# Reordering the last two attention-query projections around the final retention gate projection in the even layer

A Trainium2 kernel in Tile, reviewed for correctness before it was run.

## The reference

~~~python
import math
import jax, jax.numpy as jnp
from jax import lax
import numpy as np
D_MODEL = 1024
BATCH = 1
SEQ = 1024
DEPTH = 2
DEC_BATCH = 8
DEC_SEQ = 1
PAST_LEN = 512
PAGE_SIZE = 128
RET_HEADS = 4
RET_DIM = 128
RET_W = RET_HEADS * RET_DIM
ATT_HEADS = 4
ATT_DIM = 128
ATT_W = ATT_HEADS * ATT_DIM
IDX_HEADS = 4
IDX_DIM = 64
TOPK_MAX = 256
Q_BLOCK = 128
RET_CHUNK = 128
GDN_HEADS = 8
GDN_DIM = 128
GDN_W = GDN_HEADS * GDN_DIM
CONV_W = 4
GDN_CHUNK = 64
D_FF = 4 * D_MODEL
ROPE_THETA = 10000.0
KV_ROW = 2 * ATT_DIM + IDX_DIM
EVEN_SPLITS = (RET_W, RET_W, RET_W, RET_W, ATT_W, ATT_DIM, ATT_DIM, IDX_HEADS * IDX_DIM, IDX_DIM, IDX_HEADS)
EVEN_IN = sum(EVEN_SPLITS)
ODD_SPLITS = (3 * GDN_W, GDN_W, GDN_HEADS, GDN_HEADS)
ODD_IN = sum(ODD_SPLITS)
N_EVEN = (DEPTH + 1) // 2
N_ODD = DEPTH // 2
DEEPNORM_ALPHA = (2 * DEPTH) ** 0.25
DEEPNORM_BETA = (8 * DEPTH) ** -0.25
NEG_INF = -1e30
LN_EPS = 1e-5
kernel_name = 'hybrid_retention_dsa_gdn_decoder_step'
def split_cols(a, sizes):
    out, start = [], 0
    for s in sizes:
        out.append(a[..., start:start + s])
        start += s
    return out
def pick_chunk(length, chunk):
    return chunk if length % chunk == 0 else length
def layer_norm(x, g, b):
    xf = x.astype(jnp.float32)
    mu = xf.mean(-1, keepdims=True)
    var = jnp.square(xf - mu).mean(-1, keepdims=True)
    return ((xf - mu) * lax.rsqrt(var + LN_EPS) * g.astype(jnp.float32) + b.astype(jnp.float32)).astype(x.dtype)
def head_norm(x, g):
    xf = x.astype(jnp.float32)
    mu = xf.mean(-1, keepdims=True)
    var = jnp.square(xf - mu).mean(-1, keepdims=True)
    return ((xf - mu) * lax.rsqrt(var + LN_EPS) * g.astype(jnp.float32)).astype(x.dtype)
def rms_norm(x, g):
    xf = x.astype(jnp.float32)
    return xf * lax.rsqrt(jnp.square(xf).mean(-1, keepdims=True) + LN_EPS) * g.astype(jnp.float32)
def l2_norm(x):
    xf = x.astype(jnp.float32)
    return xf * lax.rsqrt(jnp.square(xf).sum(-1, keepdims=True) + 1e-6)
def rope(x, pos):
    d = x.shape[-1]
    inv = ROPE_THETA ** (-jnp.arange(0, d, 2, dtype=jnp.float32) / d)
    ang = pos.astype(jnp.float32)[:, None] * inv[None, :]
    shape = (pos.shape[0],) + (1,) * (x.ndim - 3) + (d // 2,)
    cos, sin = jnp.cos(ang).reshape(shape), jnp.sin(ang).reshape(shape)
    xf = x.astype(jnp.float32)
    x1, x2 = xf[..., : d // 2], xf[..., d // 2:]
    return jnp.concatenate([x1 * cos - x2 * sin, x2 * cos + x1 * sin], -1).astype(x.dtype)
def retention_log_decay():
    return jnp.log(1.0 - 2.0 ** (-5.0 - jnp.arange(RET_HEADS, dtype=jnp.float32)))
def retention_chunked(q, k, v, s0, chunk):
    f32 = jnp.float32
    B, L, H, _ = q.shape
    Dv = v.shape[-1]
    n = L // chunk
    blk = lambda a: jnp.moveaxis(a.astype(f32).reshape(B, n, chunk, H, a.shape[-1]), 1, 0)
    qc, kc, vc = blk(q), blk(k), blk(v)
    lg = retention_log_decay()
    i = jnp.arange(chunk, dtype=f32)
    rel = i[:, None] - i[None, :]
    causal = rel >= 0
    dmat = jnp.where(causal, jnp.exp(lg[:, None, None] * jnp.where(causal, rel, 0.0)), 0.0)
    qdec = jnp.exp(lg[None, :] * (i[:, None] + 1.0))
    kdec = jnp.exp(lg[None, :] * (chunk - 1.0 - i[:, None]))
    cdec = jnp.exp(lg * chunk)
    o_intra = jnp.einsum('nbhij,nbjhe->nbihe', jnp.einsum('nbihd,nbjhd->nbhij', qc, kc) * dmat, vc)
    def step(s, inp):
        qi, ki, vi = inp
        o = jnp.einsum('bihd,bhde->bihe', qi * qdec[None, :, :, None], s)
        s = s * cdec[None, :, None, None] + jnp.einsum('bjhd,bjhe->bhde', ki * kdec[None, :, :, None], vi)
        return s, o
    s, o_inter = lax.scan(step, s0.astype(f32), (qc, kc, vc))
    o = jnp.moveaxis(o_intra + o_inter, 0, 1).reshape(B, L, H, Dv)
    return o, s
def gated_delta_chunked(q, k, v, g, beta, s0, chunk):
    f32 = jnp.float32
    B, L, H, _ = q.shape
    Dv = v.shape[-1]
    n = L // chunk
    blk4 = lambda a: a.astype(f32).reshape(B, n, chunk, H, a.shape[-1]).transpose(1, 0, 3, 2, 4)
    blk3 = lambda a: a.astype(f32).reshape(B, n, chunk, H).transpose(1, 0, 3, 2)
    qc, kc, vc = blk4(q), blk4(k), blk4(v)
    gc = jnp.cumsum(blk3(g), axis=-1)
    bc = blk3(beta)
    i = jnp.arange(chunk)
    tri = i[:, None] >= i[None, :]
    strict = i[:, None] > i[None, :]
    diff = gc[..., :, None] - gc[..., None, :]
    gam = jnp.where(tri, jnp.exp(jnp.where(tri, diff, 0.0)), 0.0)
    kb = kc * bc[..., None]
    m = jnp.where(strict, jnp.einsum('nbhid,nbhjd->nbhij', kb, kc) * gam, 0.0)
    eye = jnp.eye(chunk, dtype=f32)
    t_inv = lax.linalg.triangular_solve(eye + m, jnp.broadcast_to(eye, m.shape), left_side=True, lower=True)
    u = jnp.einsum('nbhij,nbhje->nbhie', t_inv, vc * bc[..., None])
    w = jnp.einsum('nbhij,nbhjd->nbhid', t_inv, kb * jnp.exp(gc)[..., None])
    aqk = jnp.where(tri, jnp.einsum('nbhid,nbhjd->nbhij', qc, kc) * gam, 0.0)
    qg = qc * jnp.exp(gc)[..., None]
    kg = kc * jnp.exp(gc[..., -1:] - gc)[..., None]
    glast = jnp.exp(gc[..., -1])
    def step(s, inp):
        u_i, w_i, qg_i, kg_i, a_i, gl_i = inp
        v_new = u_i - jnp.einsum('bhcd,bhde->bhce', w_i, s)
        o = jnp.einsum('bhcd,bhde->bhce', qg_i, s) + jnp.einsum('bhij,bhje->bhie', a_i, v_new)
        s = s * gl_i[..., None, None] + jnp.einsum('bhcd,bhce->bhde', kg_i, v_new)
        return s, o
    s, o = lax.scan(step, s0.astype(f32), (u, w, qg, kg, aqk, glast))
    return o.transpose(1, 0, 3, 2, 4).reshape(B, L, H, Dv), s
def causal_conv_silu(x, w, buf):
    L = x.shape[1]
    xp = jnp.concatenate([buf.astype(x.dtype), x], axis=1)
    y = sum(xp[:, j:j + L] * w[j] for j in range(CONV_W))
    return jax.nn.silu(y), xp[:, L:]
def dsa_attend(q, qi, wi, qpos, k_all, v_all, ki_all, top_k):
    kpos = jnp.arange(k_all.shape[1])
    causal = kpos[None, :] <= qpos[:, None]
    rel = jax.nn.relu(jnp.einsum('bqhd,bkd->bqhk', qi, ki_all).astype(jnp.float32))
    score = jnp.einsum('bqhk,bqh->bqk', rel, wi.astype(jnp.float32)) * IDX_DIM ** -0.5
    score = jnp.where(causal[None], score, NEG_INF)
    _, idx = lax.top_k(score, top_k)
    valid = idx <= qpos[None, :, None]
    bidx = jnp.arange(k_all.shape[0])[:, None, None]
    k_sel, v_sel = k_all[bidx, idx], v_all[bidx, idx]
    logits = jnp.einsum('bqhd,bqkd->bqhk', q, k_sel).astype(jnp.float32) * ATT_DIM ** -0.5
    prob = jax.nn.softmax(jnp.where(valid[:, :, None, :], logits, NEG_INF), axis=-1)
    return jnp.einsum('bqhk,bqkd->bqhd', prob.astype(v_sel.dtype), v_sel)
def even_mixer(h, pos, kv_past, ret_s0, w_in, w_out, ret_gn, n_q_blocks):
    B, L, _ = h.shape
    rq, rk, rv, rg, aq, ak, av, iq, ik, iw = split_cols(h @ w_in, EVEN_SPLITS)
    rq = rope(rq.reshape(B, L, RET_HEADS, RET_DIM), pos)
    rk = rope(rk.reshape(B, L, RET_HEADS, RET_DIM), pos) * RET_DIM ** -0.5
    rv = rv.reshape(B, L, RET_HEADS, RET_DIM)
    ret_o, ret_s = retention_chunked(rq, rk, rv, ret_s0, pick_chunk(L, RET_CHUNK))
    ret_o = head_norm(ret_o.astype(h.dtype), ret_gn).reshape(B, L, RET_W) * jax.nn.silu(rg)
    aq = rope(aq.reshape(B, L, ATT_HEADS, ATT_DIM), pos)
    ak = rope(ak, pos)
    iq = rope(iq.reshape(B, L, IDX_HEADS, IDX_DIM), pos)
    ik = rope(ik, pos)
    iw = iw * IDX_HEADS ** -0.5
    new_kv = jnp.concatenate([ak, av, ik], -1)
    keys = new_kv if kv_past is None else jnp.concatenate([kv_past.astype(new_kv.dtype), new_kv], 1)
    k_all, v_all, ki_all = split_cols(keys, (ATT_DIM, ATT_DIM, IDX_DIM))
    top_k = min(TOPK_MAX, keys.shape[1] // 4)
    bs = L // n_q_blocks
    blocks = lambda a: jnp.moveaxis(a.reshape((B, n_q_blocks, bs) + a.shape[2:]), 1, 0)
    att = lax.map(lambda a: dsa_attend(a[0], a[1], a[2], a[3], k_all, v_all, ki_all, top_k),
                  (blocks(aq), blocks(iq), blocks(iw), pos.reshape(n_q_blocks, bs)))
    att = jnp.moveaxis(att, 0, 1).reshape(B, L, ATT_W)
    y = jnp.concatenate([ret_o, att], -1) @ w_out
    return y, ret_s, new_kv
def odd_mixer(h, ssm_s0, conv_buf, w_in, w_out, conv_w, a_log, dt_bias, gn):
    B, L, _ = h.shape
    qkv, z, a, b = split_cols(h @ w_in, ODD_SPLITS)
    qkv, new_buf = causal_conv_silu(qkv, conv_w, conv_buf)
    q, k, v = [t.reshape(B, L, GDN_HEADS, GDN_DIM) for t in split_cols(qkv, (GDN_W, GDN_W, GDN_W))]
    q = l2_norm(q) * GDN_DIM ** -0.5
    k = l2_norm(k)
    g = -jnp.exp(a_log.astype(jnp.float32)) * jax.nn.softplus(a.astype(jnp.float32) + dt_bias.astype(jnp.float32))
    beta = jax.nn.sigmoid(b.astype(jnp.float32))
    o, s = gated_delta_chunked(q, k, v, g, beta, ssm_s0, pick_chunk(L, GDN_CHUNK))
    o = rms_norm(o, gn) * jax.nn.silu(z.reshape(B, L, GDN_HEADS, GDN_DIM).astype(jnp.float32))
    y = o.reshape(B, L, GDN_W).astype(h.dtype) @ w_out
    return y, s, new_buf
def run_trunk(x, c, pos, kv_past, ret_s0, ssm_s0, conv_s0, n_q_blocks, p):
    kv_new, ret_new, ssm_new, conv_new = [], [], [], []
    sc = jax.nn.silu(c)
    for l in range(DEPTH):
        mod = (sc @ p['ada_w'][l] + p['ada_b'][l])[:, None, :]
        sh_m, sc_m, gt_m, sh_f, sc_f, gt_f = jnp.split(mod, 6, axis=-1)
        hm = x * (1.0 + sc_m) + sh_m
        if l % 2 == 0:
            i = l // 2
            y, s, kv = even_mixer(hm, pos, kv_past[i], ret_s0[i], p['even_w_in'][i], p['even_w_out'][i],
                                  p['ret_gn'][i], n_q_blocks)
            ret_new.append(s)
            kv_new.append(kv)
        else:
            j = l // 2
            y, s, buf = odd_mixer(hm, ssm_s0[j], conv_s0[j], p['odd_w_in'][j], p['odd_w_out'][j], p['odd_conv'][j],
                                  p['odd_a_log'][j], p['odd_dt_bias'][j], p['odd_gn'][j])
            ssm_new.append(s)
            conv_new.append(buf)
        x = layer_norm(DEEPNORM_ALPHA * x + (1.0 + gt_m) * y, p['ln_g'][l, 0], p['ln_b'][l, 0])
        hf = x * (1.0 + sc_f) + sh_f
        f = jnp.square(jax.nn.relu(hf @ p['mlp_up'][l])) @ p['mlp_down'][l]
        x = layer_norm(DEEPNORM_ALPHA * x + (1.0 + gt_f) * f, p['ln_g'][l, 1], p['ln_b'][l, 1])
    return x, jnp.stack(kv_new), jnp.stack(ret_new), jnp.stack(ssm_new), jnp.stack(conv_new)
def setup_inputs(seed: int = 0) -> dict:
    key = jax.random.key(seed)
    ks = jax.random.split(key, 26)
    f32 = jnp.float32
    n_pages = PAST_LEN // PAGE_SIZE
    n_pool = (DEC_BATCH * n_pages * 5) // 4
    nrm = lambda k, shape, s=1.0: s * jax.random.normal(k, shape, f32)
    perm = jax.random.permutation(ks[5], n_pool)[: DEC_BATCH * n_pages]
    dt = jnp.exp(jax.random.uniform(ks[20], (N_ODD, GDN_HEADS), f32, math.log(1e-3), math.log(1e-1)))
    return {
        'x_prompt': nrm(ks[0], (BATCH, SEQ, D_MODEL)),
        'x_sample': nrm(ks[1], (DEC_BATCH, DEC_SEQ, D_MODEL)),
        'c_prompt': nrm(ks[2], (BATCH, D_MODEL)),
        'c_sample': nrm(ks[3], (DEC_BATCH, D_MODEL)),
        'cache_kv': nrm(ks[4], (N_EVEN, n_pool, PAGE_SIZE, KV_ROW)),
        'page_table': perm.reshape(DEC_BATCH, n_pages).astype(jnp.int32),
        'state_ret': nrm(ks[6], (N_EVEN, DEC_BATCH, RET_HEADS, RET_DIM, RET_DIM), 0.5),
        'state_ssm': nrm(ks[7], (N_ODD, DEC_BATCH, GDN_HEADS, GDN_DIM, GDN_DIM), 0.1),
        'state_conv': nrm(ks[8], (N_ODD, DEC_BATCH, CONV_W - 1, 3 * GDN_W)),
        'ada_w': nrm(ks[9], (DEPTH, D_MODEL, 6 * D_MODEL), 0.2 * D_MODEL ** -0.5),
        'ada_b': nrm(ks[10], (DEPTH, 6 * D_MODEL), 0.02),
        'ln_g': 1.0 + nrm(ks[11], (DEPTH, 2, D_MODEL), 0.02),
        'ln_b': nrm(ks[12], (DEPTH, 2, D_MODEL), 0.02),
        'mlp_up': nrm(ks[13], (DEPTH, D_MODEL, D_FF), D_MODEL ** -0.5),
        'mlp_down': nrm(ks[14], (DEPTH, D_FF, D_MODEL), DEEPNORM_BETA * D_FF ** -0.5),
        'even_w_in': nrm(ks[15], (N_EVEN, D_MODEL, EVEN_IN), D_MODEL ** -0.5),
        'even_w_out': nrm(ks[16], (N_EVEN, RET_W + ATT_W, D_MODEL), DEEPNORM_BETA * (RET_W + ATT_W) ** -0.5),
        'ret_gn': 1.0 + nrm(ks[17], (N_EVEN, RET_HEADS, RET_DIM), 0.02),
        'odd_w_in': nrm(ks[18], (N_ODD, D_MODEL, ODD_IN), D_MODEL ** -0.5),
        'odd_w_out': nrm(ks[23], (N_ODD, GDN_W, D_MODEL), DEEPNORM_BETA * GDN_W ** -0.5),
        'odd_conv': nrm(ks[19], (N_ODD, CONV_W, 3 * GDN_W), CONV_W ** -0.5),
        'odd_a_log': jnp.log(jax.random.uniform(ks[21], (N_ODD, GDN_HEADS), f32, 1.0, 16.0)),
        'odd_dt_bias': dt + jnp.log(-jnp.expm1(-dt)),
        'odd_gn': 1.0 + nrm(ks[22], (N_ODD, GDN_DIM), 0.02),
    }
def reference(x_prompt, x_sample, c_prompt, c_sample, cache_kv, page_table, state_ret, state_ssm, state_conv,
              ada_w, ada_b, ln_g, ln_b, mlp_up, mlp_down, even_w_in, even_w_out, ret_gn,
              odd_w_in, odd_w_out, odd_conv, odd_a_log, odd_dt_bias, odd_gn):
    p = {'ada_w': ada_w, 'ada_b': ada_b, 'ln_g': ln_g, 'ln_b': ln_b, 'mlp_up': mlp_up, 'mlp_down': mlp_down,
         'even_w_in': even_w_in, 'even_w_out': even_w_out, 'ret_gn': ret_gn,
         'odd_w_in': odd_w_in, 'odd_w_out': odd_w_out, 'odd_conv': odd_conv,
         'odd_a_log': odd_a_log, 'odd_dt_bias': odd_dt_bias, 'odd_gn': odd_gn}
    B, T, _ = x_prompt.shape
    Bd, Td, _ = x_sample.shape
    past_len = page_table.shape[1] * cache_kv.shape[2]
    pos_p = jnp.arange(T)
    ret0 = [jnp.zeros((B, RET_HEADS, RET_DIM, RET_DIM), jnp.float32)] * N_EVEN
    ssm0 = [jnp.zeros((B, GDN_HEADS, GDN_DIM, GDN_DIM), jnp.float32)] * N_ODD
    conv0 = [jnp.zeros((B, CONV_W - 1, 3 * GDN_W), x_prompt.dtype)] * N_ODD
    y_prompt, kv_p, ret_p, ssm_p, conv_p = run_trunk(x_prompt, c_prompt, pos_p, [None] * N_EVEN, ret0, ssm0, conv0,
                                                     T // Q_BLOCK, p)
    pos_s = past_len + jnp.arange(Td)
    kv_past = [cache_kv[i][page_table].reshape(Bd, past_len, KV_ROW) for i in range(N_EVEN)]
    y_sample, kv_s, ret_s, ssm_s, conv_s = run_trunk(x_sample, c_sample, pos_s, kv_past,
                                                     [state_ret[i] for i in range(N_EVEN)],
                                                     [state_ssm[j] for j in range(N_ODD)],
                                                     [state_conv[j] for j in range(N_ODD)], 1, p)
    return (y_prompt, y_sample, kv_p, kv_s, ret_p, ret_s, ssm_p, ssm_s, conv_p, conv_s)
_drawn_inputs = setup_inputs
def setup_inputs(seed=0):
    import zlib
    import numpy as np
    out = dict(_drawn_inputs(seed))
    spreads = {}
    factors = {'ret_gn': 8.0, 'odd_gn': 8.0}
    for name, (base, spread) in spreads.items():
        noise = np.random.default_rng([zlib.crc32(name.encode()), seed]).standard_normal(out[name].shape)
        drawn = base * np.exp(spread * noise) if base else spread * noise
        out[name] = __import__('jax').numpy.asarray(drawn.astype(out[name].dtype))
    for name, factor in factors.items():
        out[name] = (out[name] * factor).astype(out[name].dtype)
    return out
~~~

## The kernel before

This version passed the check below.

Parts that the change does not touch are left out, as marked.

~~~python
import numpy as np
import concourse.bass as bass
import concourse.tile as tile
from concourse import mybir
import concourse._compat as _compat
def _quiet(msg, *args, **kwargs):
    pass
_compat.warn_once_per_call_stack = _quiet
_compat.log.warn_once_per_call_stack = _quiet
F32 = mybir.dt.float32
F32R = mybir.dt.float32r
I32 = mybir.dt.int32
AF = mybir.ActivationFunctionType
OP = mybir.AluOpType
AX = mybir.AxisListType
PSUM = bass.MemoryType.PSUM
DRAM = bass.MemoryType.DRAM
D = 1024
NP = 1024
NS = 8
T = NP + NS
CH = 128
NCH = NP // CH
BLK = [(0, 384), (384, 768), (768, T)]
BLK4 = [(0, 256), (256, 512), (512, 768), (768, T)]
HB4 = [(0, 256), (256, 512), (512, 772), (772, T)]
ALPHA = float(4 ** 0.25)
EPS = 1e-5
BIG = 3.0e38
NEG = -float(2 ** 100)
PAST = 512
E_IN = 3140
C_RQ, C_RK, C_RV, C_RG = 0, 512, 1024, 1536
C_AQ, C_AK, C_AV, C_IQ, C_IK = 2048, 2560, 2688, 2816, 3072
QKV = 3072
ISQ = float(128 ** -0.5)
def _constants():
# ... lines 38 to 53 left out
    parts = {
# ... lines 55 to 68 left out
        't0': (i[:, None, None] // 64 * 8 + np.arange(8)[None, :, None]
               == np.arange(16)[None, None, :]).astype(f).reshape(CH, 128),
# ... lines 71 to 81 left out
LGAM = [float(np.log(1.0 - 2.0 ** (-5.0 - h))) for h in range(4)]
class _Ring:
    def __init__(self, pool, n, shape, dt, name):
        self.t = [pool.tile(shape, dt, name=f'{name}{i}') for i in range(n)] if pool else n
# ... lines 86 to 104 left out
class _Step:
# ... lines 106 to 152 left out
    def dense(self, tiles, blk_major, X=None, ks=range(8), after=None, only=None, ws=None):
        X = X or self.xk
# ... lines 155 to 205 left out
    def rsqrt(self, out, x, n, m, scr=None):
        V = self.nc.vector
        y, t = scr or [self.sm.tile([128, 8], F32, name=k, tag=k, bufs=2)[:n, :m] for k in ('rsi', 'rst')]
# ... lines 209 to 215 left out
    def setup(self, cn):
        nc, a = self.nc, self.a
        self.cst = {}
        self.consts(0, self.cp.tile([128, _CUTS[1]], F32, name='cst'))
# ... lines 220 to 223 left out
        self.scT = self.cp.tile([128, 8, 32], F32, name='scT')
# ... lines 225 to 230 left out
        self.modT = [self.cp.tile([128, 48, 9], F32, name=f'mod{l}') for l in range(2)]
    def vectors(self):
        nc, a = self.nc, self.a
        self.abT = self.cp.tile([128, 2, 48], F32, name='abT')
# ... lines 235 to 247 left out
        self.lnT = self.cp.tile([128, 2, 2, 2, 8], F32, name='lnT')
        nc.vector.tensor_copy(self.lnT.rearrange("p g l s j -> p (g l s j)"), p[:, 128:192])
        self.gnT = self.cp.tile([128, 5], F32, name='gnT')
        nc.vector.tensor_copy(self.gnT, p[:, 192:197])
        self.cwT = self.cp.tile([128, 4, 24], F32, name='cwT')
        nc.vector.tensor_copy(self.cwT.rearrange("p w j -> p (w j)"), p[:, 256:352])
        self.resS = self.cp.tile([128, 8, 8], F32, name='resS')
        self.accS = self.cp.tile([128, 8, 8], F32, name='accS')
        self.outT = self.dr.tile([4, 128, NP], F32, name='outT')
        self.resD = self.dr.tile([128, 8 * NP], F32, name='resD')
        self.hD = self.dr.tile([32, 128, T], F32, name='hD')
# ... lines 259 to 300 left out
    def coefs(self, l_ln, s_ln, l, i):
        nc = self.nc
        hs = self.sm.tile([128, 8, 9], F32, name='HS', tag='HS', bufs=2)
# ... lines 304 to 308 left out
        hb = self.sm.tile([128, 8, 9], F32, name='HB', tag='HB', bufs=2)
# ... lines 310 to 313 left out
        ra = self.sm.tile([128, 8], F32, name='RA', tag='RA', bufs=2)
        rb = self.sm.tile([128, 8], F32, name='RB', tag='RB', bufs=2)
# ... lines 316 to 357 left out
    def spread_fast(self, p, co, ring):
        nc = self.nc
        V = nc.vector
# ... lines 361 to 395 left out
    def spread_samples(self, v, co, fast=False):
# ... lines 397 to 404 left out
        h = self.sm.tile([128, 8, 8], F32, name='hS', tag='hS', bufs=2)
# ... lines 406 to 411 left out
    def normed(self, b, ring, final):
# ... lines 413 to 416 left out
        for g in (2 * (b % 2),):
            zz = []
            mv = self.sm.tile([128, 2, 2], F32, name='mv', tag='mv', bufs=2)
            rs = self.sm.tile([128, 2], F32, name='rs2', tag='rs2', bufs=2)
            nb = self.sm.tile([128, 2], F32, name='nb2', tag='nb2', bufs=2)
            for j in range(2):
# ... lines 423 to 426 left out
                st = self.sm.tile([128, 2, 6], F32, name='st', tag='st', bufs=3)
# ... lines 428 to 454 left out
    def normed_samples(self, ring, then):
        nc = self.nc
        V = nc.vector
        x = self.resS
        m, v, rs = [self.sm.tile([128, 8], F32, name=n, tag=n, bufs=1) for n in ('nsm', 'nsv', 'nsr')]
        q = self.sm.tile([128, 8, 8], F32, name='nsq', tag='nsq', bufs=1)
# ... lines 461 to 529 left out
    def gates(self, l, i):
        g = self.sm.tile([128, 8, 9], F32, name='G1', tag='G1', bufs=2)
# ... lines 532 to 550 left out
    def out_proj(self, w, l, after):
# ... lines 552 to 559 left out
        X = lambda k: self.xk(k)
# ... lines 561 to 566 left out
    def up_pass(self, src, j, halves, c4s, banks, steps=0, act=False):
        nc = self.nc
        V = nc.vector
# ... lines 570 to 599 left out
        X, Y, Q = range(3)
# ... lines 601 to 630 left out
    def mlp(self, l):
        nc = self.nc
        up, down = self.a['mlp_up'][l], self.a['mlp_down'][l]
        W, N = self.W, self.N
        g = self.gates(l, 5)
        B = self.bank
# ... lines 637 to 640 left out
        G = 8
# ... lines 642 to 682 left out
        for n, (ck, pl) in enumerate(order):
            X = lambda k: (pl[k], pl[4 + k])
# ... lines 685 to 728 left out
    def arena(self, cp):
        self.W, self.N = [None] * 10, [None] * 14
        self.renew(self.W, range(10))
        n8 = cp.tile([128, 8 * NP + 8], F32, name='N0')
        self.N[:8] = [n8[:, NP * i:NP * i + NP] for i in range(7)] + [n8[:, 7 * NP:8 * NP + 8]]
        self.renew(self.N, range(8, 14))
        self.M = cp.tile([128, 576], F32, name='M')
        self.n8 = n8[:, :8 * NP]
    def renew(self, x, slots, dt=F32):
        for i in slots:
            n = ([1056] * 7 + [1059] * 2 + [T], [0] * 8 + [T, T, T, 1040, 1040, T])[x is self.N][i]
            name = 'WN'[x is self.N] + str(i)
            x[i] = self.cp.tile([128, n], dt, name=name, tag=name)
# ... lines 742 to 744 left out
    def fast_tiles(self):
        W, N = self.W, self.N
# ... lines 747 to 749 left out
    def run(self, stop=None):
        nc, tc, a = self.nc, self.tc, self.a
        with tc.tile_pool(name='cp', bufs=1) as self.cp, tc.tile_pool(name='sm', bufs=2) as self.sm, \
                tc.tile_pool(name='wp', bufs=1) as self.wp, \
                tc.tile_pool(name='dr', bufs=1, space=DRAM) as self.dr, \
                tc.tile_pool(name='ps', bufs=1, space=PSUM) as self.ps:
            self.bank = [self.ps.tile([128, 512], F32, name=f'bank{i}') for i in range(8)]
# ... lines 757 to 760 left out
            self.XH, self.XL = [self.cp.tile([128, 8, T], F32R, name=n) for n in ('XH', 'XL')]
            self.arena(self.cp)
            W, N = self.W, self.N
# ... lines 764 to 800 left out
            self.settle()
    def rope(self, raw, tabs, half, out, sw=None):
        nc = self.nc
        sw = self.r_raw() if sw is None else sw
        for p in range(0, raw.shape[0], 2 * half):
            nc.sync.dma_start(sw[p:p + half], raw[p + half:p + 2 * half])
            nc.sync.dma_start(sw[p + half:p + 2 * half], raw[p:p + half])
        nc.vector.tensor_tensor(out, raw, tabs[0], op=OP.mult)
        nc.vector.tensor_tensor(sw, sw, tabs[1], op=OP.mult)
        nc.vector.tensor_tensor(out, out, sw, op=OP.add)
    def natural(self, src, out, tag, scale=None, rows=128):
        nc = self.nc
        for g in range(2):
            p = self.side(tag)
            for j in range(4):
                c = 4 * g + j
                nc.tensor.transpose(p[:, rows * j:rows * j + rows], src[:rows, 128 * c:128 * c + 128],
                                    self.ident[:rows, :rows])
            o = out[:, 4 * g:4 * g + 4, :]
            i = p[:, :4 * rows].rearrange("p (j r) -> p j r", j=4)
            if scale is None:
                nc.scalar.copy(o, i)
            else:
                nc.scalar.mul(o, i, scale)
    def sample_rows(self, src, out, tag, rows=128, scale=None):
        nc = self.nc
        p = self.side(tag)
        nc.tensor.transpose(p[:8, :rows], src[:rows, NP:T], self.ident[:rows, :rows])
        if scale is None:
            nc.vector.tensor_copy(out, p[:8, :rows])
        else:
            nc.vector.tensor_scalar(out, p[:8, :rows], scale, None, op0=OP.mult)
    def even(self):
        nc, tc, a = self.nc, self.tc, self.a
        w = a['even_w_in'][0]
        W, N = self.W, self.N
        mis = _Carve(self.M)
        S = {4: N[0][:, 0:640], 2: N[0][:, 640:1024], 3: N[7][:, 0:512], 5: N[2][:, :768], 6: N[3][:, :896],
             7: N[4][:, :1024]}
        SS = N[7][:32, 512:1025]
        aqS, akS, avS = mis(128, 8, 4), mis(128, 8), mis(128, 8)
        dd = [self.dr.tile(list(x), F32, name=n) for n, x in (('aqD', (4, 128, T)), ('akD', (128, T)),
                                                              ('vD', (128, 8, 128)))]
        smo, tiles = self.even_proj(mis, w, S, SS, aqS, akS, avS, *dd)
        self.attention(smo, tiles, S, SS, *dd, aqS, akS, avS)
    def even_proj(self, mis, w, S, SS, aqS, akS, avS, aqD, akD, vD):
        nc, tc, a = self.nc, self.tc, self.a
        self.banks(d=2, tn=2, m=2, a=1, o=1)
        self.rings['t2'] = self.rings['tn']
        W, N = self.W, self.N
        adw = _ring(*[t[:, :1024] for t in (N[6], N[12], N[11], N[13])])
        self.back = self.ada(0, (1, 2), adw)
        t = lambda *x: [y[:, :T] for y in x]
        cs = t(N[8], N[9])
        rq, rk = _ring(*t(W[4], W[5])), _ring(*t(N[10], W[0]))
        rg_, vn_, kn_ = t(W[1], W[2], W[3])
        on = _ring(*[N[11][:, 512 * i:512 * i + 512].rearrange("p (j e) -> p j e", j=4) for i in range(2)])
        qS, kS, vS, gS, oS = [mis(128, 4, 8) for _ in range(5)]
        ep = _Carve(W[9])
        kvS = ep(8, 320)
        jj = N[1]
        sall = N[13][:, :1024].rearrange("p (c e) -> p c e", c=8)
        scr = N[13]
        ctab = [rk.t[1], rg_]
        def tables():
            for i in range(2):
                nc.sync.dma_start(ctab[i], a['tabs'][2 + i])
            yield
        self.weave(1)
        self.under.insert(2, (256, tables()))
        def raw_tile(c0, m, done, func=None):
            hold = {}
            def ev(b, ps):
                if b == 0:
                    hold['r'] = self.r_raw()
                b0, b1 = self.blk[b]
                nc.scalar.copy(hold['r'][:m, b0:b1], ps[:m, :b1 - b0])
                if b1 == T:
                    done(hold['r'])
            return ((lambda: (self.wload(w[:, c0:c0 + m], 8, m), 0)), m, ev)
        iqT = rq.t
        ikT = rk.t[0]
        ikr = {}
        def ev_ik(b, ps):
            if b == 0:
                ikr['r'] = self.r_raw()
            b0, b1 = self.blk[b]
            n = b1 - b0
            nc.scalar.copy(ikr['r'][0:68, b0:b1], ps[0:68, :n])
            if b1 == T:
                self.rope(ikr['r'][:64], [c[:64] for c in ctab], 32, ikT[:64], vn_[:64])
                nc.sync.dma_start(ikT[64:128], ikT[:64])
        self.blk = BLK4
        self.dense([raw_tile(C_IQ, 128, lambda r: self.rope(r, ctab, 32, iqT[0], vn_)),
                    raw_tile(C_IQ + 128, 128, lambda r: self.rope(r, ctab, 32, iqT[1], kn_)),
                    ((lambda: (self.wload(w[:, C_IK:C_IK + 68], 8, 68), 0)), 68, ev_ik)], True)
        self.blk = BLK
        self.consts(1, N[5])
        for i in range(2):
            nc.gpsimd.dma_start(cs[i], a['tabs'][i])
        iwn = mis(128, 9, 4)
        p = self.side('tn')
        for c in range(9):
            n = 128 if c < 8 else 8
            nc.tensor.transpose(p[:n, 4 * c:4 * c + 4], ikr['r'][64:68, 128 * c:128 * c + n], self.ident[64:68, 64:68])
        nc.vector.tensor_scalar(iwn[:, 0:8], p[:, 0:32].rearrange("p (c h) -> p c h", h=4), 0.0625, None, op0=OP.mult)
        nc.vector.tensor_scalar(iwn[:8, 8], p[:8, 32:36], 0.0625, None, op0=OP.mult)
        for r in range(2, 8):
            n = 128 * (r + 1)
            for k0 in range(0, n, 512):
                kw = min(512, n - k0)
                dst = S[r][:, k0:k0 + kw]
                for h in range(4):
                    pb = 64 * (h % 2)
                    ps = self.side('m')
                    nc.tensor.matmul(ps[:, :kw], iqT[h // 2][pb:pb + 64, 128 * r:128 * r + 128],
                                     ikT[pb:pb + 64, k0:k0 + kw], start=True, stop=True)
                    x = on().rearrange("p c e -> p (c e)")
                    nc.scalar.activation(x[:, :kw], ps[:, :kw], AF.Relu)
                    if h == 0:
                        nc.vector.tensor_scalar(dst, x[:, :kw], iwn[:, r, 0:1], None, op0=OP.mult)
                    else:
                        nc.vector.scalar_tensor_tensor(dst, x[:, :kw], iwn[:, r, h:h + 1], dst, op0=OP.mult, op1=OP.add)
            dst = S[r][:, 128 * r:128 * r + 128]
            nc.vector.tensor_tensor(dst, dst, self.c('cm'), op=OP.min)
        self.gather_pages(kn_[0:1, 768:800])
        self.natural(ikT, kn_[:, :512].rearrange("p (c r) -> p c r", c=8), 'tn', rows=64)
        kv = a['kv_prompt'][0, 0].rearrange("(c p) r -> p c r", p=128)
        nc.gpsimd.dma_start(kv[:, :, 256:320], kn_[:, :512].rearrange("p (c r) -> p c r", c=8))
        self.sample_rows(ikT, kvS[:, 256:320], 'tn', rows=64)
        srch = self.search_init(mis, S, SS, jj)
        self.sample_scores(ep, iqT, ikT, iwn, SS, (vn_, kn_), scr)
        self.tap('SS', SS)
        def aq_tile(h):
            hold = {}
            def ev(b, ps):
                if b == 0:
                    hold['r'], hold['s'], hold['o'] = self.r_raw(), self.r_raw(), rq()
                b0, b1 = self.blk[b]
                x = slice(b0, b1)
                r, sw, o = [hold[k][:, x] for k in 'rso']
                nc.scalar.copy(r, ps[:, :x.stop - x.start])
                self.rope(r, [c[:, x] for c in cs], 64, o, sw)
                nc.gpsimd.dma_start(aqD[h, :, x], o)
                if b1 == T:
                    nc.vector.tensor_copy(aqS[:, :, h], hold['o'][:, NP:T])
            c0 = C_AQ + 128 * h
            return ((lambda: (self.wload(w[:, c0:c0 + 128], 8, 128), 0)), 128, ev)
        def ev_ak(r):
            o = rk()
            self.rope(r, cs, 64, o)
            nc.gpsimd.dma_start(akD, o)
            nc.vector.tensor_copy(akS, o[:, NP:T])
            x = kn_[:, :NP].rearrange("p (c r) -> p c r", c=8)
            self.natural(o, x, 'tn')
            nc.gpsimd.dma_start(kv[:, :, 0:128], x)
            self.sample_rows(o, kvS[:, 0:128], 'tn')
        def ev_av(r):
            nc.vector.tensor_copy(avS, r[:, NP:T])
            x = vn_[:, :NP].rearrange("p (c r) -> p c r", c=8)
            self.natural(r, x, 'tn')
            nc.gpsimd.dma_start(kv[:, :, 128:256], x)
            nc.gpsimd.dma_start(vD, x)
            self.sample_rows(r, kvS[:, 128:256], 'tn')
            nc.gpsimd.dma_start(a['kv_sample'].rearrange("a b o r -> (a b o) r"), kvS)
        def step(t, n=2):
            self.dense([t], False)
            for _ in range(n):
                next(srch, None)
        step(raw_tile(C_AK, 128, ev_ak))
        step(raw_tile(C_AV, 128, ev_av))
        for h in range(2):
            step(aq_tile(h))
        ku = [ep(128, 96) for _ in range(2)]
        for x in ku:
            nc.vector.memset(x, 0.0)
        for h in range(4):
            ctx = {}
            def ev_q(r):
                ctx['q'] = rq()
                self.rope(r, cs, 64, ctx['q'])
                nc.vector.tensor_copy(qS[:, h, :], ctx['q'][:, NP:T])
            def ev_k(r):
                ctx['k'] = rk()
                self.rope(r, cs, 64, ctx['k'])
                nc.vector.tensor_copy(kS[:, h, :], ctx['k'][:, NP:T])
            def ev_v(r):
                ctx['v'] = r
                nc.vector.tensor_copy(vS[:, h, :], r[:, NP:T])
            def ev_g(b, ps):
                b0, b1 = self.blk[b]
                nc.scalar.activation(rg_[:, b0:b1], ps[:, :b1 - b0], AF.Silu)
                if b1 == T:
                    nc.vector.tensor_copy(gS[:, h, :], rg_[:, NP:T])
            step(raw_tile(C_RQ + 128 * h, 128, ev_q))
            step(raw_tile(C_RK + 128 * h, 128, ev_k))
            step(raw_tile(C_RV + 128 * h, 128, ev_v))
            self.work()
            self.jobs = [self.ret_head(h, ctx['q'], ctx['k'], ctx['v'], vn_, kn_, rg_, sall, on),
                         self.ret_samples(h, qS, kS, vS, oS, adw.t[0], ku)]
            step(((lambda: (self.wload(w[:, C_RG + 128 * h:C_RG + 128 * h + 128], 8, 128), 0)), 128, ev_g))
        for h in range(2, 4):
            step(aq_tile(h))
        self.work()
        for _ in srch:
            pass
        smo = self.ret_samples_out(ep(32, 128), qS, kS, vS, gS, oS)
        self.renew(self.N, (12,))
        return smo, [N[12], rk.t[0], rk.t[1], rg_, vn_, kn_, scr] + on.t + rq.t + cs
    def ret_head(self, h, qT, kT, vT, vn, kn, rg, sall, on):
        nc = self.nc
        self.drain()
        vv, kk = [x[:, :NP].rearrange("p (c r) -> p c r", c=8) for x in (vn, kn)]
        self.natural(vT, vv, 'tn')
        yield
        self.natural(kT, kk, 'tn', scale=self.c('kd')[:, h:h + 1])
        yield
        am = kT[:, :NP].rearrange("p (c r) -> p c r", c=8)
        dm = self.c('dm')[:, 128 * h:128 * h + 128].rearrange("p (o i) -> p o i", o=1).broadcast_to([128, 4, 128])
        q = lambda c: qT[:, 128 * c:128 * c + 128]
        k = lambda c: kT[:, 128 * c:128 * c + 128]
        v4 = lambda p: p.rearrange("p (j r) -> p j r", j=4)
        cd = float(np.exp(LGAM[h] * CH))
        for g in range(2):
            p = self.side('m')
            for j in range(4):
                c = 4 * g + j
                nc.tensor.matmul(p[:, 128 * j:128 * j + 128], k(c), q(c), start=True, stop=True)
            nc.vector.tensor_tensor(am[:, 4 * g:4 * g + 4], v4(p), dm, op=OP.mult)
            yield
            p = self.side('m')
            for j in range(4):
                c = 4 * g + j
                nc.tensor.matmul(p[:, 128 * j:128 * j + 128], kk[:, c], vv[:, c], start=True, stop=True)
            for j in range(4):
                c = 4 * g + j
                x = p[:, 128 * j:128 * j + 128]
                if c == 0:
                    nc.scalar.copy(sall[:, 0], x)
                else:
                    nc.vector.scalar_tensor_tensor(sall[:, c], sall[:, c - 1], cd, x, op0=OP.mult, op1=OP.add)
            yield
        nc.gpsimd.dma_start(self.a['ret_prompt'][0, 0, h], sall[:, 7])
        self.rings['o'] = _ring(*self.bank[6:8])
        os_ = [on(), on()]
        for g, o in enumerate(os_):
            p = self.side('o')
            for j in range(4):
                c = 4 * g + j
                x = p[:, 128 * j:128 * j + 128]
                nc.tensor.matmul(x, am[:, c], vv[:, c], start=True, stop=c == 0)
                if c:
                    nc.tensor.matmul(x, q(c), sall[:, c - 1], start=False, stop=True)
            with self.tc.high_priority(offset=100):
                sc, nb = self.row_norm(v4(p), 128, 4, self.c('qd')[:, h:h + 1])
                for j in range(4):
                    nc.scalar.activation(o[:, j], p[:, 128 * j:128 * j + 128], AF.Identity, scale=sc[:, j:j + 1],
                                         bias=nb[:, j:j + 1])
            yield
        for _ in range(2):
            yield
        for g, o in enumerate(os_):
            p = self.side('t2')
            for j in range(4):
                nc.tensor.transpose(p[:, 128 * j:128 * j + 128], o[:, j], self.ident)
            x = rg[:, 512 * g:512 * g + 512]
            nc.vector.scalar_tensor_tensor(x, p, self.gnT[:, h:h + 1], x, op0=OP.mult, op1=OP.mult)
            yield
        nc.gpsimd.dma_start(self.outT[h], rg[:, :NP])
    def row_norm(self, x, n, m, pre):
        nc = self.nc
        st = self.sm.tile([128, 4, 6], F32, name='st4', tag='st4', bufs=2)
        mv = self.sm.tile([128, 4, 2], F32, name='mv4', tag='mv4', bufs=2)
        sc = self.sm.tile([128, 4], F32, name='sc4', tag='sc4', bufs=2)
        nb = self.sm.tile([128, 4], F32, name='nb4', tag='nb4', bufs=2)
        for j in range(m):
            nc.vector.bn_stats(st[:n, j], x[:, j])
            nc.vector.bn_aggr(mv[:n, j], st[:n, j])
        var = mv[:n, :m, 1]
        if pre is not None:
            nc.vector.tensor_scalar(var, var, pre, pre, op0=OP.mult, op1=OP.mult)
        nc.vector.tensor_scalar(var, var, EPS, None, op0=OP.add)
        self.rsqrt(sc[:n, :m], var, n, m)
        if pre is not None:
            nc.vector.tensor_scalar(sc[:n, :m], sc[:n, :m], pre, None, op0=OP.mult)
        nc.vector.scalar_tensor_tensor(nb[:n, :m], mv[:n, :m, 0], -1.0, sc[:n, :m], op0=OP.mult, op1=OP.mult)
        return sc, nb
    def thrice(self, src, dst):
        self.nc.vector.tensor_copy(dst.rearrange("p (i b) -> p i b", i=3)[:, :, 0:8],
                                   src.rearrange("p (o b) -> p o b", o=1).broadcast_to([128, 3, 8]))
    def parts8(self, p, dst, lo):
        nc = self.nc
        nc.scalar.copy(dst[:72], p[:72])
        x = slice(lo, lo + 8)
        nc.vector.tensor_tensor(dst[x], p[x], dst[x], op=OP.subtract)
    def outer8(self, r, k, u, tag):
        nc = self.nc
        k3, u3, vm = r[:72, 0:128], r[:72, 128:256], r[:72, 256:768]
        self.parts8(k, k3, 64)
        self.parts8(u, u3, 32)
        yield
        for g in range(2):
            nc.vector.tensor_tensor(vm.rearrange("p (b e) -> p b e", b=4),
                                    u3.rearrange("p (o e) -> p o e", o=1).broadcast_to([72, 4, 128]),
                                    self.c('m8')[:72, 4 * g:4 * g + 4].rearrange("p (b o) -> p b o", o=1)
                                    .broadcast_to([72, 4, 128]), op=OP.mult)
            p = self.side(tag)
            nc.tensor.matmul(p, k3, vm, start=True, stop=True)
            yield g, p
    def ret_samples(self, h, qS, kS, vS, oS, s0_, ku):
        nc = self.nc
        self.drain()
        s0 = s0_[:, :NP].rearrange("p (b e) -> p b e", b=8)
        if h == 0:
            self.renew(self.N, (12,), F32R)
        nc.gpsimd.dma_start(s0, self.a['state_ret'][0, :, h].rearrange("b d e -> d b e"))
        for i, x in enumerate((kS, vS)):
            self.thrice(x[:, h], ku[i])
        yield
        p = self.side('t2')
        for i in range(2):
            nc.tensor.transpose(p[:96, 128 * i:128 * i + 128], ku[i], self.ident)
        parts = self.outer8(self.N[12], *[p[:96, 128 * i:128 * i + 128] for i in range(2)], 'm')
        next(parts)
        p = self.side('m')
        for b in range(8):
            nc.tensor.matmul(p[:, b:b + 1], s0[:, b], qS[:, h, b:b + 1], start=True, stop=True)
        gam = float(np.exp(LGAM[h]))
        yield
        nc.vector.tensor_scalar(oS[:, h], p[:, 0:8], gam, None, op0=OP.mult)
        nc.vector.tensor_scalar(s0, s0, gam, None, op0=OP.mult)
        for g, p in parts:
            x = s0_[:, 512 * g:512 * g + 512]
            nc.vector.scalar_tensor_tensor(x, p, ISQ, x, op0=OP.mult, op1=OP.add)
        nc.gpsimd.dma_start(self.a['ret_sample'][0, :, h].rearrange("b d e -> d b e"), s0)
    def ret_samples_out(self, n, qS, kS, vS, gS, oS):
        nc = self.nc
        f = lambda x: x.rearrange("p h b -> p (h b)")
        nc.vector.scalar_tensor_tensor(f(kS), f(qS), ISQ, f(kS), op0=OP.mult, op1=OP.mult)
        yield
        p = self.side('sa')
        nc.tensor.matmul(p[:, 0:32], self.c('one'), f(kS), start=True, stop=True)
        nc.vector.tensor_tensor(f(vS), f(vS), p[:, 0:32], op=OP.mult)
        nc.vector.tensor_tensor(f(oS), f(oS), f(vS), op=OP.add)
        yield
        p = self.side('sa')
        nc.tensor.transpose(p[:32, 0:128], f(oS), self.ident)
        sc, nb = self.row_norm(p[:32, 0:128].rearrange("p (o e) -> p o e", o=1), 32, 1, None)
        nc.scalar.activation(n, p[:32, 0:128], AF.Identity, scale=sc[:32, 0:1], bias=nb[:32, 0:1])
        yield
        p = self.side('sa')
        nc.tensor.transpose(p[:, 0:32], n, self.ident[:32, :32])
        nc.vector.tensor_tensor(f(gS), f(gS), p[:, 0:32], op=OP.mult)
        nc.vector.tensor_tensor(gS, gS, self.gnT[:, 0:4].rearrange("p (h o) -> p h o", o=1).broadcast_to([128, 4, 8]),
                                op=OP.mult)
        x = (slice(None), slice(0, 4), slice(NP, T))
        nc.scalar.copy(self.XH[x], gS)
        nc.vector.tensor_tensor(self.XL[x], gS, self.XH[x], op=OP.subtract)
    def search_init(self, mis, S, SS, junk):
        nc = self.nc
        jd, ja = [junk[:, 512 * i:512 * i + 512].bitcast(mybir.dt.bfloat16) for i in range(2)]
        ft = lambda n: mis(128, 7)
        it = lambda n: ft(n).bitcast(I32)
        K, cand, m2, inc, f, nf = it('K'), it('cand'), it('m2'), it('inc'), it('f'), it('nf')
        cnt, thr, d = ft('cnt'), ft('thr'), ft('dd')
        ff, nff = f.bitcast(F32), nf.bitcast(F32)
        self.sel = (K, m2, f)
        act = (2, 3, 5, 6)
        dve = [r for r in range(2, 8) if r not in act]
        nc.vector.memset(K, 0)
        nc.vector.memset(f, 0)
        nc.vector.memset(m2, 0)
        nc.vector.memset(nf, 0)
        nc.vector.memset(cnt, 0.0)
        nc.vector.memset(thr, 0.0)
        for r in act:
            nc.vector.memset(thr[:, r - 2:r - 1], float(2 * 256 - 1 - 128 * (r + 1)))
        def count_dve(r, op):
            if r == 8:
                nc.vector.tensor_scalar(jd[:32, :513], SS, ff[:32, 6:7], -128.0, op0=op, op1=OP.add,
                                        accum_out=cnt[:32, 6:7])
            else:
                n = 128 * (r + 1)
                nc.vector.tensor_scalar(jd[:, :n], S[r], ff[:, r - 2:r - 1], -256.0, op0=op,
                                        op1=OP.add, accum_out=cnt[:, r - 2:r - 1])
        def gen():
            for bit in range(31, -1, -1):
                if bit < 31:
                    nc.vector.tensor_scalar(cand, K, 1 << bit, None, op0=OP.bitwise_or)
                    nc.vector.tensor_tensor(f, cand, m2, op=OP.bitwise_xor)
                    nc.vector.tensor_scalar(nf, f, -2 ** 31, None, op0=OP.bitwise_xor)
                for r in act:
                    n = 128 * (r + 1)
                    nc.scalar.activation(ja[:, :n], S[r], AF.Sign, bias=nff[:, r - 2:r - 1],
                                         accum_out=cnt[:, r - 2:r - 1])
                for r in dve + [8]:
                    count_dve(r, OP.is_ge)
                nc.vector.tensor_tensor(d, cnt, thr, op=OP.is_ge)
                if bit == 31:
                    nc.vector.tensor_scalar(inc, d, -1.0, None, op0=OP.mult)
                    nc.vector.tensor_scalar(K, inc, -2 ** 31, None, op0=OP.bitwise_and)
                    nc.vector.tensor_scalar(m2, inc, 0x7fffffff, -1, op0=OP.bitwise_and, op1=OP.bitwise_xor)
                else:
# ... lines 1204 to 1231 left out
    def mask_bias(self, S, col, kq, t):
        V = self.nc.vector
        rows, n = S.shape
        T_ = self.sel[2].bitcast(F32)[:rows, col:col + 1]
        g, sums = [self.sm.tile([128, 1], F32, name=x, tag=x, bufs=2)[:rows] for x in ('gk', 'gs')]
# ... lines 1237 to 1252 left out
    def gather_pages(self, ptab):
# ... lines 1254 to 1256 left out
        self.pages = [self.dr.tile([4, 128, 320], F32, name=f'pages{b}') for b in range(8)]
# ... lines 1258 to 1269 left out
    def new_key(self, q, k, out, tag):
# ... lines 1271 to 1273 left out
        t = self.sm.tile([32, 8], F32, name='nk', tag='nk', bufs=2)
        nc.vector.tensor_tensor(t, p[:32, 0:8], self.c('wm')[:32], op=OP.mult)
        nc.vector.tensor_reduce(out, t, axis=AX.X, op=OP.add)
    def sample_scores(self, ep, iqT, ikT, iwn, SS, slots, scr):
# ... lines 1278 to 1280 left out
        iwD = self.dr.tile([8, 4], F32, name='iwD')
# ... lines 1282 to 1287 left out
        R = scr[:32, 0:513]
# ... lines 1289 to 1308 left out
    def attention(self, smo, tiles, S, SS, aqD, akD, vD, aqS, akS, avS):
# ... lines 1310 to 1315 left out
        L, PT = _ring(l0, l1, l2), _ring(p0[:, :T], p1, p2, b1[:, :T])
# ... lines 1317 to 1320 left out
        for r in range(8):
# ... lines 1322 to 1326 left out
            sm = self.sm.tile([128, 4], F32, name='sum', tag='sum', bufs=3)
            for h in range(4):
                l = L()
                mx = self.sm.tile([128, 2], F32, name='mx', tag='mx', bufs=4)
# ... lines 1331 to 1368 left out
    def sample_attention(self, SS, aqS, akS, avS):
# ... lines 1370 to 1373 left out
        L = z_[:32, 256:769]
# ... lines 1375 to 1392 left out
        mx = self.sm.tile([128, 2], F32, name='mxS', tag='mxS', bufs=1)
# ... lines 1394 to 1425 left out
    def odd(self):
# ... lines 1427 to 1432 left out
        W, N = self.W, self.N
        CY = 1056
# ... lines 1435 to 1455 left out
        nbD = [self.dr.tile([8, 4, 32, 32], F32, name=f'nbD{i}') for i in range(2)]
        ubD = [self.dr.tile([8, 4, 32, 32], F32, name=f'ubD{i}') for i in range(2)]
        onD = self.dr.tile([8, 128, NP], F32, name='onD')
# ... lines 1459 to 1499 left out
        sm8 = lambda n: self.sm.tile([128, 8], F32, name=n, tag=n, bufs=2)
# ... lines 1501 to 1587 left out
        def chain(h, x):
# ... lines 1589 to 1594 left out
            S = None
            def normed(g):
                so = self.sm.tile([128, 4], F32, name='sso', tag='sso', bufs=2)
# ... lines 1598 to 1611 left out
            for c in range(8):
# ... lines 1613 to 1616 left out
                R = vr[:, y]
                if S is not None:
                    p = self.side('c')
                    nc.tensor.matmul(p[:, 0:128], kT[:, y], S, start=True, stop=True)
                    R = r_R()
# ... lines 1622 to 1630 left out
                V_ = r_W()
# ... lines 1632 to 1643 left out
                S = Sn
# ... lines 1645 to 1673 left out
        zS = self.sm.tile([128, 8, 8], F32, name='zS', tag='hS', bufs=2)
# ... lines 1675 to 1722 left out
    def gdn_gates(self, mis, raw, scr, sB):
# ... lines 1724 to 1739 left out
        V = nc.vector
# ... lines 1741 to 1778 left out
        gcD = self.dr.tile([64, 128], F32, name='gcD')
        nc.gpsimd.dma_start(gcD, gr)
        sD = self.dr.tile([2, 64], F32, name='gsD')
# ... lines 1782 to 1787 left out
    def inverse_blocks(self, N, Nb, Tb, Up, Tp, tmp, NM, nbD, ubD):
        nc = self.nc
        V = nc.vector
# ... lines 1791 to 1817 left out
    def inverse_rest(self, N, U, Up, Tp, NM, Pt, Pt2, TT):
        nc = self.nc
        V = nc.vector
# ... lines 1821 to 1875 left out
    def gdn_samples(self, gt, qS, kS, vS, states, vms, scr, scr2):
        nc, a = self.nc, self.a
        V = nc.vector
# ... lines 1879 to 1912 left out
        for h in range(8):
# ... lines 1914 to 1927 left out
            x = self.sm.tile([128, 8], F32, name='sx', tag='sx', bufs=2)
# ... lines 1929 to 1951 left out
        so = self.sm.tile([64, 1], F32, name='soS', tag='soS', bufs=1)
# ... lines 1953 to 1960 left out
_OUTS = [('y_prompt', (1, NP, D)), ('y_sample', (NS, 1, D)), ('kv_prompt', (1, 1, NP, 320)),
# ... lines 1962 to 1964 left out
def kernel(x_prompt, x_sample, c_prompt, c_sample, cache_kv, page_table, state_ret, state_ssm, state_conv,
# ... lines 1966 to 1975 left out
    for k, v in ins.items():
        arrays[f"in_{k}_dram"] = v
        a[k] = nc.dram_tensor(f"in_{k}_dram", v.shape, mybir.dt.from_np(v.dtype), kind="ExternalInput").ap()
    for i, (k, s) in enumerate(_OUTS):
        a[k] = nc.dram_tensor(f"out_{i}_dram", s, F32, kind="ExternalOutput").ap()
# ... lines 1981 to 1985 left out
~~~

## The change

The projection phase of the even layer overlaps dense tiles with generator jobs that do the retention work of the current head. The change issues the projections for attention query heads 2 and 3 right after the jobs of the last retention head are queued, ahead of that head's gate projection. The query tiles then reach DRAM earlier. The gate is consumed only at the end of the head job, so its projection goes last and `self.work()` finishes what remains.

~~~diff
--- before.py
+++ after.py
@@ -997,11 +997,12 @@
             step(raw_tile(C_RV + 128 * h, 128, ev_v))
             self.work()
             self.jobs = [self.ret_head(h, ctx['q'], ctx['k'], ctx['v'], vn_, kn_, rg_, sall, on),
                          self.ret_samples(h, qS, kS, vS, oS, adw.t[0], ku)]
+            if h == 3:
+                for i in range(2, 4):
+                    step(aq_tile(i))
             step(((lambda: (self.wload(w[:, C_RG + 128 * h:C_RG + 128 * h + 128], 8, 128), 0)), 128, ev_g))
-        for h in range(2, 4):
-            step(aq_tile(h))
         self.work()
         for _ in srch:
             pass
         smo = self.ret_samples_out(ep(32, 128), qS, kS, vS, gS, oS)
~~~

## The check

The check is the build for the chip, then a run in the instruction-level simulator with its race detector on. The run must end, and the outputs must be finite and agree with the reference within bounds. The ways it can end:

A. it passes
B. a data race: two accesses to the same memory (SBUF, PSUM or DRAM) that nothing orders, a PSUM bank conflict among them
C. a semaphore race: a wait that different increments can meet, or an increment or clear that is not ordered with a wait and can change what the wait sees
D. deadlock or hang: instructions wait on each other for ever, whether the build finds the cycle, the simulator stops, or the run times out
E. NaN or inf turns up in an output or on the way
F. wrong values: finite, but they differ from the reference by more than the check allows
G. a read of memory that was never written or still holds another tile's data, or an access out of bounds
H. the build refuses the kernel: no space, an operand or instruction that the hardware rules do not allow, or a check of the builder such as low-precision accumulation
I. the chip stops the program with an error

## The review, before the run

The tiles involved are fixed arena views handed out by `_ring`, not slots renewed per use. Tile orders accesses as the code traces them. A read traced too early gets the old contents in a well-ordered way, and a write traced too early replaces data still needed. Trace order of the interleaved generators is therefore the real contract here. The dense loop that advances the jobs is not shown, so the argument must hold for any rate.

**Checked and found safe**
- Closures: the new loop uses `i`, so `h` stays 3 for `ev_g` and `C_RG + 128 * h`.
- Search: the number of `step` calls is unchanged, so `srch` advances as often, and `for _ in srch` finishes it.
- `ctx['v']` is an `r_raw` tile. `natural(vT, ...)` reads it at the job's first resume. The two aq tiles take four raw tiles, as the next head's q and k did before.
- `ctx['k']`: `aq_tile` never calls `rk()`.
- `ret_samples` reads `qS`, `kS` and `vS`, all written before the jobs are made. `gS` is needed only in `ret_samples_out`, after the gate step.
- PSUM: the rings and the bank 6 and 7 reuse are unchanged, and Tile inserts the waits. No new slot, shape or dtype appears.

**The gate `rg_`.** There is one tile for all heads. `ev_g` writes it in the gate step, and `ret_head` reads it in `scalar_tensor_tensor(x, p, self.gnT[:, h:h + 1], x, ...)`. Earlier yields are 2 for `natural`, 4 for the score and state groups, 2 for the output groups and 2 empty ones. The reads therefore fall in resumes 11 and 12. Before the change the gate step was the first dense step after the jobs were queued. Now two whole dense steps come first. If resume 11 comes before the gate's evacuation, `rg_` still holds head 2's gated output, and `outT[3]` becomes head 3's output times that.

**The query ring `rq`.** It has two tiles, W[4] and W[5]. Calls run aq0, aq1, q0, q1, q2, q3, aq2, aq3, so the indices are 0,1,0,1,0,1,0,1. Head 3's `ctx['q']` and aq3's `hold['o']` are both W[5]. `ret_head` reads q in resumes 3 and 5 (scores) and 7 and 8 (`matmul(x, q(c), sall[:, c - 1], ...)`). Formerly aq3 came after two other dense steps; now only aq2 precedes it.

**Both constraints together.** Ring `d` has two banks and `BLK` has three blocks, so a dense tile presumably runs block by block. Say the head job gets n resumes per block.
- Old order: resumes 11 and 12 had to follow the gate evacuations, giving 3n < 12, so n ≤ 3. Resume 7 had to precede aq3's first write, giving about 7n ≥ 7, so n ≥ 1.
- New order, n = 1: aq3 writes W[5][:, 0:384] after about 4 resumes. Resume 7 then uses rope'd attention queries as head 3's retention queries.
- New order, n = 2 or 3: the two aq steps supply 6n ≥ 12 resumes, so the gate is read before its projection is traced.
- If dense instead exhausted the jobs at the end of each step, they would finish in aq2's step with the stale gate.

No plausible rate satisfies both conditions. The old order left room for both.

**Effect.** Everything read has been written, so values stay finite. There is no race, since each access is ordered, only in the wrong order. Head 3's retention output is wrong over many prompt rows. `ret_gn` is scaled by 8, so the error reaches `y_prompt` and the later prompt outputs far above rounding. The sample path is largely untouched.

The least trusted place is `step(aq_tile(i))` issued between the creation of `ret_head(3, ...)` and the gate step. The remaining doubt is the hidden scheduling in `dense`.

Chances: A 8%, B 2%, C 1%, D 2%, E 1%, F 83%, G 2%, H 1%, I 0%.

Forecast: F

## The result

The version gave wrong values.

~~~text
output 0 (1, 1024, 1024): relative error 5.823e-01 (under 2e-2 is asked for); farthest at (0, 701, 983): -2.1976184844970703 for 2.0614092350006104
output 1 (8, 1, 1024): relative error 1.644e-06 (under 2e-2 is asked for); farthest at (0, 0, 571): 0.6951285600662231 for 0.695137619972229
output 2 (1, 1, 1024, 320): relative error 3.517e-07 (under 2e-2 is asked for); farthest at (0, 0, 115, 274): -3.9969654083251953 for -3.9969630241394043
output 3 (1, 8, 1, 320): relative error 4.611e-07 (under 2e-2 is asked for); farthest at (0, 0, 0, 318): 0.8839413523674011 for 0.8839439749717712
output 4 (1, 1, 4, 128, 128): relative error 5.286e-07 (under 2e-2 is asked for); farthest at (0, 0, 3, 110, 88): 1.469962239265442 for 1.4699594974517822
output 5 (1, 8, 4, 128, 128): relative error 1.242e-07 (under 2e-2 is asked for); farthest at (0, 3, 3, 40, 122): -0.7185378670692444 for -0.7185367941856384
output 6 (1, 1, 8, 128, 128): relative error 5.384e-01 (under 2e-2 is asked for); farthest at (0, 0, 1, 54, 66): 0.9755248427391052 for 0.4379537105560303
output 7 (1, 8, 8, 128, 128): relative error 1.895e-06 (under 2e-2 is asked for); farthest at (0, 1, 2, 17, 17): -0.34141695499420166 for -0.34141963720321655
output 8 (1, 1, 3, 3072): relative error 3.749e-01 (under 2e-2 is asked for); farthest at (0, 0, 0, 1440): -0.6558539867401123 for 1.3922755718231201
output 9 (1, 8, 3, 3072): relative error 5.244e-07 (under 2e-2 is asked for); farthest at (0, 1, 2, 1668): 2.0398805141448975 for 2.0398762226104736
~~~

## The repair

A later version passed the same check. Against the failing version:

~~~diff
--- before.py
+++ after.py
@@ -925,23 +925,23 @@
             nc.vector.tensor_tensor(dst, dst, self.c('cm'), op=OP.min)
         self.gather_pages(kn_[0:1, 768:800])
         self.natural(ikT, kn_[:, :512].rearrange("p (c r) -> p c r", c=8), 'tn', rows=64)
         kv = a['kv_prompt'][0, 0].rearrange("(c p) r -> p c r", p=128)
         nc.gpsimd.dma_start(kv[:, :, 256:320], kn_[:, :512].rearrange("p (c r) -> p c r", c=8))
         self.sample_rows(ikT, kvS[:, 256:320], 'tn', rows=64)
         srch = self.search_init(mis, S, SS, jj)
         self.sample_scores(ep, iqT, ikT, iwn, SS, (vn_, kn_), scr)
         self.tap('SS', SS)
-        def aq_tile(h):
+        def aq_tile(h, out=None):
             hold = {}
             def ev(b, ps):
                 if b == 0:
-                    hold['r'], hold['s'], hold['o'] = self.r_raw(), self.r_raw(), rq()
+                    hold['r'], hold['s'], hold['o'] = self.r_raw(), self.r_raw(), (out or rq)()
                 b0, b1 = self.blk[b]
                 x = slice(b0, b1)
                 r, sw, o = [hold[k][:, x] for k in 'rso']
                 nc.scalar.copy(r, ps[:, :x.stop - x.start])
                 self.rope(r, [c[:, x] for c in cs], 64, o, sw)
                 nc.gpsimd.dma_start(aqD[h, :, x], o)
                 if b1 == T:
                     nc.vector.tensor_copy(aqS[:, :, h], hold['o'][:, NP:T])
             c0 = C_AQ + 128 * h
@@ -994,19 +994,19 @@
                     nc.vector.tensor_copy(gS[:, h, :], rg_[:, NP:T])
             step(raw_tile(C_RQ + 128 * h, 128, ev_q))
             step(raw_tile(C_RK + 128 * h, 128, ev_k))
             step(raw_tile(C_RV + 128 * h, 128, ev_v))
             self.work()
             self.jobs = [self.ret_head(h, ctx['q'], ctx['k'], ctx['v'], vn_, kn_, rg_, sall, on),
                          self.ret_samples(h, qS, kS, vS, oS, adw.t[0], ku)]
             if h == 3:
                 for i in range(2, 4):
-                    step(aq_tile(i))
+                    step(aq_tile(i, rk if i == 3 else rq))
             step(((lambda: (self.wload(w[:, C_RG + 128 * h:C_RG + 128 * h + 128], 8, 128), 0)), 128, ev_g))
         self.work()
         for _ in srch:
             pass
         smo = self.ret_samples_out(ep(32, 128), qS, kS, vS, gS, oS)
         self.renew(self.N, (12,))
         return smo, [N[12], rk.t[0], rk.t[1], rg_, vn_, kn_, scr] + on.t + rq.t + cs
     def ret_head(self, h, qT, kT, vT, vn, kn, rg, sall, on):
         nc = self.nc
~~~

## Which parts matter

Each of these was run through the same check:

- only the part of the repair at lines 934 to 934 (from `def aq_tile(h):`) of the failing version: gave wrong values, as before
- the repair without its part at lines 938 to 938 (from `hold['r'], hold['s'], hold['o'] = self.r_raw(), self.r_raw(), rq()`) of the failing version: gave wrong values, as before
- the repair without its part at lines 1003 to 1003 (from `step(aq_tile(i))`) of the failing version: gave wrong values, as before

## Why

The fault is that the second moved query tile overwrites retention queries that the last head's job has not finished reading.

`rq` is built by `rq, rk = _ring(*t(W[4], W[5])), _ring(*t(N[10], W[0]))`, so it holds two tiles. From the last head on, `rq()` is called three times in a row: in `ev_q` for head 3 (`ctx['q'] = rq()`), in `aq_tile(2)` and in `aq_tile(3)`. If the ring hands out its two tiles in turn, the third call returns the tile of the first, wherever the ring began. The result of `aq_tile(3)` therefore lands on head 3's `ctx['q']`.

`ret_head` is a generator, and its body is traced piece by piece as the jobs are advanced. It reads that tile late, through `q = lambda c: qT[:, 128 * c:128 * c + 128]`: first for the scores, then in `nc.tensor.matmul(x, q(c), sall[:, c - 1], start=False, stop=True)`. The scores fall in its third and fifth resumes, the state products in its seventh and eighth.

In the passing version the gate step and `aq_tile(2)` both came before `aq_tile(3)`. The change puts only `aq_tile(2)` ahead of it, so its writes are traced one dense step earlier, which is three blocks of `BLK`. Tile keeps conflicting accesses to a tile in the order they are traced. The job's later reads are thus properly ordered after the overwrite and see attention queries. No race and no NaN can come of it.

The message fits:
- Output 4, the prompt retention state, agrees, since it is built from k and v alone.
- Every sample output agrees, since `qS` is copied inside `ev_q`.
- By the code, the attention queries sent to `aqD` stay correct; only the retention reads suffer.
- Output 0 fails, and so do outputs 6 and 8, which are computed in the odd layer from layer 0's result.

Output 8 says more. It holds the last three prompt rows of the odd layer's qkv projection. Layer 0 carries the retention query to these rows row by row. Its error of 3.749e-01 puts wrong queries in the 768-to-end columns. So even the last block of `aq_tile(3)` was traced before head 3's last reads of those columns.

The repair gives `aq_tile` an `out` argument, uses it in `(out or rq)()`, and passes `rk` for query head 3. In `rk` the latest tile is head 3's `ctx['k']`. The next call returns the other tile, last used for head 2's keys, whose jobs are finished if `self.work()` runs them to the end before head 3's jobs are queued. `aq_tile(2)` may stay on `rq`, because its tile last held head 2's queries.

This is a cure: the two live values no longer share memory. All three edits form one change. With the `def aq_tile(h):` part alone, or without line 938, or without line 1003, `aq_tile(3)` still calls `rq()`, and each of these runs gave wrong values as before. The repair without the signature edit was not run.

The repair leaves the gate projection after both query tiles and passes. The late gate was therefore no fault at the rate at which `dense` really advances the jobs.

Three things are not settled. Most of `_Ring` and of `dense` is left out, so the alternation and the rate are inferred. Nor is it known whether the score reads were corrupted too, or only the state products.

## On a chip

Yes. The wrong order is in the traced program, and the semaphores would faithfully enforce it, so a chip would compute at least part of head 3's retention from attention queries and give wrong values in outputs 0, 6 and 8 with no error. This rests on the code; no chip run is shown.

## The review in hindsight

The review was right in letter and cause. The deciding step was counting the ring calls: "Head 3's `ctx['q']` and aq3's `hold['o']` are both W[5]", followed by placing the reads of q in resumes 3, 5, 7 and 8 and noting that only aq2 now came before aq3. It also predicted finite values and a largely untouched sample path, and the run bears both out.

It led with the gate `rg_`, which did not act, and gave the two hazards equal standing, joined by "No plausible rate satisfies both conditions". The repaired version keeps the gate last and passes, so only the query-ring branch happened. The rate that separates the branches is set in code that is left out, so the review could not have decided this by reading.

## What to carry to other kernels

When a step is moved ahead of work still running in generators, list the ring calls between the value's allocation and its last read; in a ring of n tiles handed out in turn, the n-th further call returns the same memory. Automatic ordering follows trace order, so such reuse of a fixed tile can give finite, wrong numbers that a race detector does not report. Use the outputs that still agree to narrow the fault: here a correct retention state beside a wrong prompt output cleared the keys and values that entered the state, and left the query and the gate among the suspects.
